# Second token half of the post-mix RMS statistic: split-precision sums, and the placement of the mean among the first FFN products

A Trainium2 kernel in Tile, reviewed for correctness before it was run.

## The reference

~~~python
import jax, jax.numpy as jnp
from jax import lax
import numpy as np
D_MODEL = 1024
BATCH = 1
SEQ = 512
DEPTH = 1
CHUNK = 64
PLE_DIM = 256
EPS = 1e-6
D_SGU = 1024
SGU_BLOCK = 128
SGU_HEADS = 8
SGU_HEAD_DIM = D_SGU // SGU_HEADS
D_CONV = 1024
CONV_WIDTH = 31
D_POOL = 1024
POOL_WINDOWS = (2, 4, 8, 16)
POOL_GROUPS = len(POOL_WINDOWS)
POOL_GROUP_DIM = D_POOL // POOL_GROUPS
N_BRANCH = 3
D_IN = 2 * D_SGU + 2 * D_CONV + D_POOL + N_BRANCH * D_MODEL
SPLITS = (2 * D_SGU, 2 * D_SGU + 2 * D_CONV, 2 * D_SGU + 2 * D_CONV + D_POOL)
D_FF = -(-8 * D_MODEL // (3 * 256)) * 256
kernel_name = "hybrid_sgu_conformer_pool_block"
def rms_norm(x, g):
    xf = x.astype(jnp.float32)
    y = xf * lax.rsqrt(jnp.mean(xf * xf, axis=-1, keepdims=True) + EPS)
    return (y * g.astype(jnp.float32)).astype(x.dtype)
def layer_norm(x, g, b):
    xf = x.astype(jnp.float32)
    mu = jnp.mean(xf, axis=-1, keepdims=True)
    xc = xf - mu
    var = jnp.mean(xc * xc, axis=-1, keepdims=True)
    y = xc * lax.rsqrt(var + EPS) * g.astype(jnp.float32) + b.astype(jnp.float32)
    return y.astype(x.dtype)
def sgu_mask():
    c = jnp.arange(SGU_BLOCK) // CHUNK
    return c[None, :] <= c[:, None]
def spatial_gating(z, w_s, b_s, g_v, b_v):
    u, v = jnp.split(z, 2, axis=-1)
    v = layer_norm(v, g_v, b_v)
    bsz, s, _ = v.shape
    nb = s // SGU_BLOCK
    v = v.reshape(bsz, nb, SGU_BLOCK, SGU_HEADS, SGU_HEAD_DIM)
    w = jnp.where(sgu_mask()[None], w_s, jnp.zeros_like(w_s))
    mixed = jnp.einsum('hij,bnjhc->bnihc', w, v) + b_s.T[None, None, :, :, None]
    return u * mixed.reshape(bsz, s, D_SGU)
def conformer_conv(z, w_dw, b_dw, g_ln, b_ln):
    a, gate = jnp.split(z, 2, axis=-1)
    h = a * jax.nn.sigmoid(gate)
    h = lax.conv_general_dilated(
        h, w_dw, window_strides=(1,), padding=((CONV_WIDTH - 1, 0),),
        dimension_numbers=('NWC', 'WIO', 'NWC'),
        feature_group_count=D_CONV) + b_dw
    h = layer_norm(h, g_ln, b_ln)
    return jax.nn.silu(h)
def multiscale_pool(z, w_pool, s_pool):
    bsz, s, _ = z.shape
    zf = z.astype(jnp.float32)
    cs = jnp.cumsum(zf, axis=1)
    t = jnp.arange(1, s + 1, dtype=jnp.float32)
    outs = []
    for gi, w in enumerate(POOL_WINDOWS):
        sl = slice(gi * POOL_GROUP_DIM, (gi + 1) * POOL_GROUP_DIM)
        c = cs[..., sl]
        prev = jnp.pad(c[:, :s - w], ((0, 0), (w, 0), (0, 0)))
        cnt = jnp.minimum(t, float(w))[None, :, None]
        outs.append((c - prev) / cnt - zf[..., sl])
    pooled = jnp.stack(outs, axis=2).astype(z.dtype)
    mixed = jnp.einsum('bsgc,gcd->bsgd', pooled, w_pool)
    return mixed.reshape(bsz, s, D_POOL) * s_pool
def setup_inputs(seed: int = 0) -> dict:
    key = jax.random.key(seed)
    ks = jax.random.split(key, 32)
    f32 = jnp.float32
    def nrm(k, shape, scale):
        return jax.random.normal(k, shape, f32) * scale
    def gain(k, shape):
        return 1.0 + 0.05 * jax.random.normal(k, shape, f32)
    L = DEPTH
    return {
        "x": nrm(ks[0], (BATCH, SEQ, D_MODEL), 1.0),
        "p": nrm(ks[1], (DEPTH, BATCH, SEQ, PLE_DIM), 1.0),
        "g_mix_pre": gain(ks[2], (L, D_MODEL)),
        "w_in": nrm(ks[3], (L, D_MODEL, D_IN), D_MODEL ** -0.5),
        "w_sgu_s": nrm(ks[4], (L, SGU_HEADS, SGU_BLOCK, SGU_BLOCK), SGU_BLOCK ** -0.5),
        "b_sgu_s": 1.0 + 0.1 * jax.random.normal(ks[5], (L, SGU_HEADS, SGU_BLOCK), f32),
        "g_sgu_v": gain(ks[6], (L, D_SGU)),
        "b_sgu_v": nrm(ks[7], (L, D_SGU), 0.02),
        "w_sgu_out": nrm(ks[8], (L, D_SGU, D_MODEL), D_SGU ** -0.5),
        "w_dw": nrm(ks[9], (L, CONV_WIDTH, 1, D_CONV), CONV_WIDTH ** -0.5),
        "b_dw": nrm(ks[10], (L, D_CONV), 0.02),
        "g_conv_ln": gain(ks[11], (L, D_CONV)),
        "b_conv_ln": nrm(ks[12], (L, D_CONV), 0.02),
        "w_conv_out": nrm(ks[13], (L, D_CONV, D_MODEL), D_CONV ** -0.5),
        "w_pool": nrm(ks[14], (L, POOL_GROUPS, POOL_GROUP_DIM, POOL_GROUP_DIM), POOL_GROUP_DIM ** -0.5),
        "s_pool": 1.0 + 0.1 * jax.random.normal(ks[15], (L, D_POOL), f32),
        "w_pool_out": nrm(ks[16], (L, D_POOL, D_MODEL), D_POOL ** -0.5),
        "w_out": nrm(ks[17], (L, D_MODEL, D_MODEL), D_MODEL ** -0.5),
        "g_mix_post": gain(ks[18], (L, D_MODEL)),
        "g_ffn_pre": gain(ks[19], (L, D_MODEL)),
        "w_ffn_in": nrm(ks[20], (L, D_MODEL, 2 * D_FF), D_MODEL ** -0.5),
        "w_ffn_out": nrm(ks[21], (L, D_FF, D_MODEL), D_FF ** -0.5),
        "g_ffn_post": gain(ks[22], (L, D_MODEL)),
        "w_ple": nrm(ks[23], (L, PLE_DIM, D_MODEL), PLE_DIM ** -0.5),
        "w_ple_gate": nrm(ks[24], (L, D_MODEL, D_MODEL), D_MODEL ** -0.5),
    }
def reference(x, p, g_mix_pre, w_in, w_sgu_s, b_sgu_s, g_sgu_v, b_sgu_v, w_sgu_out,
              w_dw, b_dw, g_conv_ln, b_conv_ln, w_conv_out, w_pool, s_pool, w_pool_out,
              w_out, g_mix_post, g_ffn_pre, w_ffn_in, w_ffn_out, g_ffn_post,
              w_ple, w_ple_gate):
    h = x
    bsz, s, _ = x.shape
    for i in range(DEPTH):
        hn = rms_norm(h, g_mix_pre[i])
        proj = hn @ w_in[i]
        z_sgu, z_conv, z_pool, z_gate = jnp.split(proj, SPLITS, axis=-1)
        br_a = spatial_gating(jax.nn.gelu(z_sgu), w_sgu_s[i], b_sgu_s[i],
                              g_sgu_v[i], b_sgu_v[i]) @ w_sgu_out[i]
        br_b = conformer_conv(z_conv, w_dw[i], b_dw[i],
                              g_conv_ln[i], b_conv_ln[i]) @ w_conv_out[i]
        br_c = multiscale_pool(z_pool, w_pool[i], s_pool[i]) @ w_pool_out[i]
        gates = jax.nn.sigmoid(z_gate).reshape(bsz, s, N_BRANCH, D_MODEL)
        merged = gates[:, :, 0] * br_a + gates[:, :, 1] * br_b + gates[:, :, 2] * br_c
        h = h + rms_norm(merged @ w_out[i], g_mix_post[i])
        hn = rms_norm(h, g_ffn_pre[i])
        f_gate, f_up = jnp.split(hn @ w_ffn_in[i], 2, axis=-1)
        f = (jax.nn.silu(f_gate) * f_up) @ w_ffn_out[i]
        h = h + rms_norm(f, g_ffn_post[i])
        h = h + jax.nn.sigmoid(h @ w_ple_gate[i]) * (p[i] @ w_ple[i])
    return h
_drawn_inputs = setup_inputs
def setup_inputs(seed=0):
    import zlib
    import numpy as np
    out = dict(_drawn_inputs(seed))
    spreads = {}
    factors = {'g_sgu_v': 3.367, 'b_sgu_v': 8.0, 'b_dw': 3.926, 'g_conv_ln': 2.706, 'b_conv_ln': 8.0}
    for name, (base, spread) in spreads.items():
        noise = np.random.default_rng([zlib.crc32(name.encode()), seed]).standard_normal(out[name].shape)
        drawn = base * np.exp(spread * noise) if base else spread * noise
        out[name] = __import__('jax').numpy.asarray(drawn.astype(out[name].dtype))
    for name, factor in factors.items():
        out[name] = (out[name] * factor).astype(out[name].dtype)
    return out
~~~

## The kernel before

This version passed the check below.

~~~python
from contextlib import ExitStack, contextmanager
import concourse.bass as bass
import concourse.tile as tile
from concourse import mybir
from concourse._compat import with_exitstack
F32 = mybir.dt.float32
F32R = mybir.dt.float32r
BF16 = mybir.dt.bfloat16
I32 = mybir.dt.int32
AF = mybir.ActivationFunctionType
ALU = mybir.AluOpType
PSUM = bass.MemoryType.PSUM
P = 128
T = 512
H = 256
D = 1024
KT = D // P
NB = T // P
Q = 32
NQ = P // Q
WIDTH = 31
DFF = 2816
FT = DFF // P
EPS = 1e-6
WINDOWS = (2, 4, 8, 16)
GROUPS = (0, 1, 2, 3)
RSQRT_SEED = 1597404670.0
RSQRT_C1, RSQRT_C2, RSQRT_S = 1.50821101, 0.50740908, 0.375 ** 0.2
HALVES = (slice(0, H), slice(H, T))
FULL = slice(0, T)
VECS = (
    "g_mix_pre", "b_dw", "g_conv_ln", "b_conv_ln", "s_pool",
    "g_mix_post", "g_ffn_pre", "g_ffn_post", "b_sgu_s",
)
N_VEC = len(VECS) * KT
N_RAW = 3
N_FIRST = 2 * N_RAW * P
N_WARM = 8
TAPS = (4, 4, 5, 2, 5)
TAPS_U = 4
X_AHEAD = (1, 2, 4, 8, 8, 8, 8, 8)
DMA_K = 5
STAT_K, STAT_A, STAT_H = 3, 14, 7
K_HALF = 3
MIX_CUT = ((0,), (1,))
MIX_SUM = (0, 1)
PLE_STAT = 2
PLE_CUT = {4: (0,), 5: (1,), 6: (2, 3, 4, 5, 6, 7)}
class InOrder:
    def __init__(self, tc):
        self.tc, self.on = tc, False
    def engine(self, engine):
        order = self
        class Engine:
            def __getattr__(self, name):
                op = getattr(engine, name)
                def call(*args, **kw):
                    inst = op(*args, **kw)
                    return order.tc.keep_in_program_order(inst) if order.on else inst
                return call
        return Engine()
    @contextmanager
    def __call__(self, on=True):
        was, self.on = self.on, on
        yield
        self.on = was
@with_exitstack
def hybrid_block(
    ctx: ExitStack,
    tc: tile.TileContext,
    xT, pT, vecs, gb_v, w_first, w_sgu, w_mix, w_pool, w_ffn_in, w_ffn_out, w_ple, w_ple_gate, out,
):
    nc = tc.nc
    order = InOrder(tc)
    dve, act_e = order.engine(nc.vector), order.engine(nc.scalar)
    pe_order = InOrder(tc)
    pe = pe_order.engine(order.engine(nc.tensor))
    dram = ctx.enter_context(tc.tile_pool(name="dram", bufs=KT, space=bass.MemoryType.DRAM))
    const = ctx.enter_context(tc.tile_pool(name="const", bufs=1))
    stream = ctx.enter_context(tc.tile_pool(name="stream", bufs=3))
    wide = ctx.enter_context(tc.tile_pool(name="wide", bufs=2))
    act = ctx.enter_context(tc.tile_pool(name="act", bufs=8))
    tmp = ctx.enter_context(tc.tile_pool(name="tmp", bufs=6))
    stat = ctx.enter_context(tc.tile_pool(name="stat", bufs=2))
    psum = ctx.enter_context(tc.tile_pool(name="psum", bufs=7, space=PSUM))
    def bank(name):
        return psum.tile([P, T], F32, tag="ps", name=name)
    def wide_tile(name):
        return wide.tile([P, KT, T], F32, tag="wide", name=name)
    def slot(tag, name, dt=F32R, shape=(2, T)):
        return act.tile([P, *shape], dt, tag=tag, name=name, bufs=6 if tag == "tm" else 8)
    def t2(name, n=T):
        return tmp.tile([P, n], F32, tag="t2", name=name)
    def row(name):
        return stat.tile([P, T], F32, tag="row", name=name)
    vec = const.tile([P, N_VEC + WIDTH * KT], F32, name="vec")
    x_all = wide_tile("x_all")
    first_all = wide.tile([P, KT * T], F32, tag="wide", name="first_all")
    first_raw = []
    def first_cuts(k):
        return ((0, 2 * P), (2 * P, N_FIRST)) if k == 0 else ((0, N_FIRST),)
    nc.scalar.dma_start(out=vec[:, :N_VEC], in_=vecs[:, :N_VEC])
    x_ahead = 0
    for k in range(KT):
        if k < 5:
            first_raw.append(first_all[:, k * N_FIRST:(k + 1) * N_FIRST])
        else:
            first_raw.append(slot("hn", "first_raw", F32, (D,))[:, :N_FIRST])
        while x_ahead < X_AHEAD[k]:
            nc.sync.dma_start(out=x_all[:, x_ahead], in_=xT[:, x_ahead])
            x_ahead += 1
        for c0, c1 in first_cuts(k):
            nc.sync.dma_start(out=first_raw[k][:, c0:c1], in_=w_first[k][:, c0:c1])
    def col(name, k):
        i = VECS.index(name) * KT + k
        return vec[:, i:i + 1]
    def tap(k, j):
        i = N_VEC + k * WIDTH + j
        return vec[:, i:i + 1]
    mean_mat = const.tile([P, P], F32R, name="mean_mat")
    dve.memset(mean_mat.bitcast(F32), 1.0 / D)
    warm = const.tile([P, 1], F32, name="warm")
    act_e.copy(warm, mean_mat.bitcast(F32)[:, :1])
    warm_up = const.tile([P, T], BF16, name="warm_up")
    dve.memset(warm_up, 0.0)
    ps = psum.tile([P, T], F32, tag="pst", name="ps_warm", bufs=1)
    for n in N_WARM * (T,) + (H,):
        pe.matmul(ps[:, :n], lhsT=warm_up[:, :P], rhs=warm_up[:, :n], start=True, stop=True)
    cnt_i = const.tile([P, WINDOWS[-1]], I32, name="cnt_i")
    nc.gpsimd.iota(cnt_i, pattern=[[1, WINDOWS[-1]]], base=1, channel_multiplier=0)
    rcnt = const.tile([P, WINDOWS[-1]], F32, name="rcnt")
    dve.tensor_copy(rcnt, cnt_i)
    dve.reciprocal(rcnt, rcnt)
    def split(hi, lo, src):
        act_e.copy(hi, src)
        dve.tensor_tensor(out=lo, in0=src, in1=hi, op=ALU.subtract)
    def split_scaled(hi, lo, src, scale):
        act_e.activation(out=hi, in_=src, func=AF.Copy, scale=scale)
        dve.scalar_tensor_tensor(out=lo, in0=src, scalar=scale, in1=hi,
                                       op0=ALU.mult, op1=ALU.subtract)
    def split_dma(hi, lo, src):
        act_e.copy(hi, src)
        act_e.activation(out=lo, in_=src, func=AF.Copy, scale=-1.0)
        nc.gpsimd.dma_start(out=lo, in_=src, accum_op=ALU.add)
    class Weights:
        AHEAD = 2
        def __init__(self):
            self.todo, self.ready, self.split = [], [], split_dma
        def add(self, src, tag=None):
            self.todo.append((src, tag))
        def _next(self):
            src, tag = self.todo.pop(0)
            n = src.shape[1]
            raw = stream.tile([P, D], F32, tag="raw", name="raw")
            nc.sync.dma_start(out=raw[:, :n], in_=src)
            if tag is None:
                hi = stream.tile([P, D], F32R, tag="hi", name="hi")
                lo = stream.tile([P, D], F32R, tag="lo", name="lo")
            else:
                hi = slot(tag, "w_hi", shape=(D,))
                lo = slot(tag, "w_lo", shape=(D,))
            self.split(hi[:, :n], lo[:, :n], raw[:, :n])
            self.ready.append((hi, lo))
        def ahead(self, n):
            while self.todo and len(self.ready) < n:
                self._next()
        def get(self, ahead=AHEAD):
            self.ahead(1)
            got = self.ready.pop(0)
            self.ahead(ahead)
            return got
    weights = Weights()
    def mm3(out, wh, wl, xh, xl, first, last):
        pe.matmul(out, lhsT=wh, rhs=xh, start=first, stop=False)
        pe.matmul(out, lhsT=wh, rhs=xl, start=False, stop=False)
        pe.matmul(out, lhsT=wl, rhs=xh, start=False, stop=last)
    def blk(w, k):
        return w[:, k * P:(k + 1) * P]
    def product(ps, w, acts, hs=FULL, k0=0, last=True, between=None):
        hi, lo = w
        for i, a in enumerate(acts):
            if between and 2 * i == len(acts):
                between()
            mm3(ps[:, hs], blk(hi, i), blk(lo, i), a[:, 0, hs], a[:, 1, hs],
                k0 + i == 0, last and i == len(acts) - 1)
    def product_k_outer(banks, blocks, acts, hs, ks=range(KT), started=False, between=None):
        done = 0
        for k in ks:
            for w, x in ((0, 0), (1, 0), (0, 1)):
                for ps, block in zip(banks, blocks):
                    if between:
                        between(done)
                    done += 1
                    pe.matmul(ps[:, hs], lhsT=blk(block[w], k), rhs=acts[k][:, x, hs],
                              start=k == w == x == 0 and not started,
                              stop=k == len(acts) - 1 and x == 1)
    background = []
    def drain(n):
        for _ in range(min(n, len(background))):
            with order():
                background.pop(0)()
    def rsqrt(y, a, t):
        dve.tensor_scalar(out=y.bitcast(I32), in0=a.bitcast(I32), scalar1=-0.5,
                          scalar2=RSQRT_SEED, op0=ALU.mult, op1=ALU.add)
        dve.tensor_tensor(out=t, in0=y, in1=y, op=ALU.mult)
        dve.scalar_tensor_tensor(out=t, in0=t, scalar=-RSQRT_C2 * RSQRT_S, in1=a,
                                 op0=ALU.mult, op1=ALU.mult)
        dve.scalar_tensor_tensor(out=y, in0=t, scalar=RSQRT_C1 * RSQRT_S, in1=y,
                                 op0=ALU.add, op1=ALU.mult)
        third_order(y, a, t)
    def table_rsqrt(y, a, t):
        table_guess(y, a)
        third_order(y, a, t)
    def table_guess(y, a):
        act_e.activation(out=y, in_=a, func=AF.Abs_reciprocal_sqrt, scale=RSQRT_S ** -2)
    def load_table(func):
        act_e.activation(out=warm, in_=mean_mat.bitcast(F32)[:, :1], func=func)
    def third_order(y, a, t):
        dve.tensor_tensor(out=t, in0=y, in1=y, op=ALU.mult)
        dve.tensor_tensor(out=t, in0=t, in1=a, op=ALU.mult)
        dve.scalar_tensor_tensor(out=t, in0=t, scalar=-10.0 / 3.0 * RSQRT_S ** 2, in1=t,
                                 op0=ALU.add, op1=ALU.mult)
        dve.scalar_tensor_tensor(out=y, in0=t, scalar=5.0 * RSQRT_S ** 4, in1=y,
                                 op0=ALU.add, op1=ALU.mult)
    def channel_mean(sums, halves=None):
        ps = psum.tile([P, T], F32, tag="pst", name="ps_stat", bufs=1)
        ps = ps[:, :sums.shape[1]]
        if halves is None:
            pe.matmul(ps, lhsT=mean_mat.bitcast(F32), rhs=sums, start=True, stop=True)
        else:
            for i, half in enumerate(halves):
                pe.matmul(ps, lhsT=mean_mat, rhs=half, start=i == 0, stop=i == 1)
        return ps
    def split_sums(sums):
        halves = [tmp.tile([P, T], F32R, tag="t2", name="sum_half") for _ in range(2)]
        split(*halves, sums)
        return halves
    def inv_rms(sums, y, halves=None, rsqrt=rsqrt):
        rsqrt(y, channel_mean(sums, halves), t2("rs_t", sums.shape[1]))
    def square(src, name="sq"):
        sq = t2(name, src.shape[1])
        act_e.activation(out=sq, in_=src, func=AF.Square)
        return sq
    def add_square(sums, src, i, engine):
        if i == 0:
            act_e.activation(out=sums, in_=src, func=AF.Square)
        else:
            add_sq(sums, square(src), i, engine)
    def add_sq(sums, sq, i, engine):
        if i == 1:
            dve.scalar_tensor_tensor(out=sums, in0=sq, scalar=EPS * D / P, in1=sums,
                                     op0=ALU.add, op1=ALU.add)
        else:
            engine.tensor_tensor(out=sums, in0=sums, in1=sq, op=ALU.add)
    C_U, C_V, C_A, C_G, C_P, C_M = 0, 8, 16, 24, 32, 40
    S_SGU, S_CONV, S_POOL, S_OUT = 64, 72, 80, 88
    N_HALF = 2
    N_PAIR = 3
    def add_mix(*blocks):
        for b in blocks:
            weights.add(w_mix[b])
    for k in range(N_RAW, KT):
        add_mix(C_A + k, C_G + k)
    add_mix(*range(C_V, C_V + 8))
    weights.add(w_sgu, "tm")
    add_mix(*range(C_U, C_U + 8))
    SGU_LAG = 6
    for n in range(KT + SGU_LAG):
        if n < KT:
            add_mix(C_M + n)
        if n >= SGU_LAG:
            add_mix(S_SGU + n - SGU_LAG)
    for g in GROUPS:
        add_mix(C_P + 2 * g, C_P + 2 * g + 1)
        if 0 < g < GROUPS[-1]:
            weights.add(w_pool[g - 1])
    POOL_LAG = 3
    for n in range(KT + POOL_LAG):
        if n < KT:
            add_mix(C_M + 16 + n)
        if n == 0:
            weights.add(w_pool[GROUPS[-2]])
        if n == POOL_LAG:
            weights.add(w_pool[GROUPS[-1]])
        if n >= POOL_LAG:
            add_mix(S_POOL + n - POOL_LAG)
    add_mix(*range(C_M + 8, C_M + 16))
    add_mix(*range(S_CONV, S_CONV + KT))
    for n in range(KT):
        weights.add(w_mix[S_OUT + n], "tm" if KT - N_HALF <= n < KT - 1 else None)
    for b in range(2 * FT):
        weights.add(w_ffn_in[b], "br" if b < 4 else "tm" if 6 <= b < 9 else None)
    ffn_out_cuts = ((0, 8), (8, 15), (15, 22))
    N_LAST = 3
    def add_out(n, c):
        c0, c1 = ffn_out_cuts[c]
        weights.add(w_ffn_out[n][:, c0 * P:c1 * P])
    for n in range(KT - 2):
        for c in range(3):
            add_out(n, c)
    for n, c in ((KT - 2, 0), (KT - 1, 0), (KT - 2, 1), (KT - 2, 2)):
        add_out(n, c)
    weights.add(pT, "hn")
    weights.add(w_ple[0], "hn")
    add_out(KT - 1, 1)
    add_out(KT - 1, 2)
    weights.add(w_ple[1], "hn")
    for n in range(KT):
        weights.add(w_ple_gate[n], "hn" if n == 0 else None)
    xg = [slot("br", f"xg{k}") for k in range(KT)]
    x_sums = row("x_sums")
    first = []
    for k in range(KT):
        if k < 7:
            pair = [slot("cv" if k < 4 else "tm", "first", shape=(D,)) for _ in range(2)]
        else:
            pair = [stream.tile([P, D], F32R, tag=t, name=t) for t in ("hi", "lo")]
        first.append([w[:, :N_FIRST] for w in pair])
    def x_high(k):
        act_e.activation(out=xg[k][:, 0], in_=x_all[:, k], func=AF.Copy, scale=col("g_mix_pre", k))
    def x_low(k):
        dve.scalar_tensor_tensor(out=xg[k][:, 1], in0=x_all[:, k], scalar=col("g_mix_pre", k),
                                 in1=xg[k][:, 0], op0=ALU.mult, op1=ALU.subtract)
    def w_split(k):
        for c0, c1 in first_cuts(k):
            hi, lo = (w[:, c0:c1] for w in first[k])
            (split_dma if k >= DMA_K else split)(hi, lo, first_raw[k][:, c0:c1])
    def x_square(k):
        add_square(x_sums, x_all[:, k], k, dve)
    h_conv = [slot("cv", f"h_conv{i}", F32) for i in range(4)]
    acc = [slot("cv", f"acc{i}", F32) for i in range(4)]
    def h_of(k):
        return h_conv[k // 2][:, k % 2, :]
    def acc_of(k):
        return acc[k // 2][:, k % 2, :]
    def conv_first(k):
        dve.tensor_scalar(out=acc_of(k), in0=h_of(k), scalar1=tap(k, WIDTH - 1),
                                    scalar2=col("b_dw", k), op0=ALU.mult, op1=ALU.add)
    def conv_tap(k, s):
        dve.scalar_tensor_tensor(
            out=acc_of(k)[:, s:], in0=h_of(k)[:, :T - s], scalar=tap(k, WIDTH - 1 - s),
            in1=acc_of(k)[:, s:], op0=ALU.mult, op1=ALU.add)
    def conv_add(k):
        if k == 1:
            nc.gpsimd.tensor_tensor(out=conv_sum, in0=acc_of(0), in1=acc_of(1), op=ALU.add)
        elif k > 1:
            nc.gpsimd.tensor_tensor(out=conv_sum, in0=conv_sum, in1=acc_of(k), op=ALU.add)
    def queue_conv(k):
        background.append(lambda: conv_first(k))
        for s in range(1, WIDTH):
            background.append(lambda s=s: conv_tap(k, s))
        background.append(lambda: conv_add(k))
    def glu(k, ps_a, ps_g, scale=None):
        sig = t2("sig")
        src = ps_g
        if scale is not None:
            dve.tensor_tensor(out=sig, in0=ps_g, in1=scale, op=ALU.mult)
            src = sig
        act_e.activation(out=sig, in_=src, func=AF.Sigmoid)
        if scale is not None:
            dve.tensor_tensor(out=sig, in0=sig, in1=scale, op=ALU.mult)
        dve.tensor_tensor(out=h_of(k), in0=ps_a, in1=sig, op=ALU.mult)
        queue_conv(k)
    hn = [slot("hn", f"hn{k}") for k in range(KT)]
    x_inv = row("x_inv")
    conv_sum = row("conv_sum")
    banks = [bank("ps_first") for _ in range(2 * N_RAW)]
    def first_product(k, passes, js=range(2 * N_RAW)):
        for w, a in passes:
            for j in js:
                pe.matmul(banks[j], lhsT=blk(first[k][w], j), rhs=xg[k][:, a],
                          start=k == 0 and w == a == 0, stop=k == KT - 1 and w == 1)
    passes = ((0, 0), (0, 1), (1, 0))
    with order():
        (c0, c1), cut = first_cuts(0)
        hi, lo = (w[:, c0:c1] for w in first[0])
        dve.tensor_copy(hi, first_raw[0][:, c0:c1])
        x_high(0)
        dve.tensor_tensor(out=lo, in0=first_raw[0][:, c0:c1], in1=hi, op=ALU.subtract)
        x_low(0)
        hi, lo = (w[:, slice(*cut)] for w in first[0])
        split(hi, lo, first_raw[0][:, slice(*cut)])
        first_product(0, passes, range(c1 // P))
        first_product(0, passes, range(c1 // P, 2 * N_RAW))
        x_square(0)
        x_high(1)
        w_split(1)
        x_low(1)
        x_square(1)
        x_square(2)
        first_product(1, passes)
        x_high(2)
        w_split(2)
        x_low(2)
        for k in range(3, 6):
            x_square(k)
        first_product(2, passes)
        x_high(3)
        w_split(3)
        for k in range(6, KT):
            x_square(k)
        x_low(3)
        for k in (4, 5):
            x_high(k)
            w_split(k)
            if k == 4:
                x_halves = split_sums(x_sums)
            x_low(k)
        first_product(3, passes[:2])
        ps_x = channel_mean(x_sums, x_halves)
        first_product(3, passes[2:])
        for k in range(4, KT):
            if k >= 6:
                x_high(k)
                w_split(k)
        weights.ahead(2)
        weights.split = split
        rsqrt(x_inv, ps_x, t2("rs_t"))
        x_low(6)
        x_low(7)
        low = None
        for i in range(KT):
            t = t2("nrm")
            dve.scalar_tensor_tensor(out=t, in0=x_all[:, i], scalar=col("g_mix_pre", i),
                                     in1=x_inv, op0=ALU.mult, op1=ALU.mult)
            act_e.copy(hn[i][:, 0], t)
            if low:
                low()
            low = lambda i=i, t=t: dve.tensor_tensor(out=hn[i][:, 1], in0=t, in1=hn[i][:, 0],
                                                     op=ALU.subtract)
        low()
        for k in range(4, KT):
            first_product(k, passes)
    nc.sync.dma_start(out=vec[:, N_VEC:], in_=vecs[:, N_VEC:])
    for k in range(N_RAW):
        glu(k, banks[2 * k], banks[2 * k + 1], x_inv)
    for k in range(N_RAW, KT):
        pair = []
        for _ in range(2):
            ps = bank("ps_ag")
            w = weights.get()
            with order():
                product(ps, w, hn)
            pair.append(ps)
            drain(TAPS[0])
        glu(k, *pair)
    def natural(dst, evacuate, taps):
        for c in range(2):
            banks = [bank("ps_nat") for _ in range(NB)]
            for kk in range(4):
                hi, lo = weights.get()
                for b in range(NB):
                    if b == NB // 2:
                        yield c, kk, 0
                    ts = slice(b * P, (b + 1) * P)
                    for j in range(2):
                        k = 2 * kk + j
                        a = hn[k]
                        ws = slice(j * T, (j + 1) * T)
                        pe.matmul(banks[b], lhsT=a[:, 0, ts], rhs=hi[:, ws],
                                         start=k == 0, stop=False)
                        pe.matmul(banks[b], lhsT=a[:, 1, ts], rhs=hi[:, ws],
                                         start=False, stop=False)
                        pe.matmul(banks[b], lhsT=a[:, 0, ts], rhs=lo[:, ws],
                                         start=False, stop=k == KT - 1)
                drain(taps)
                if kk == 3:
                    for b in range(NB):
                        evacuate(dst, b, c, banks[b])
                yield c, kk, 1
    def blocks_of(t):
        return t.rearrange("p a b -> p (a b)").rearrange("p (g n a) -> p n g a", n=NB, a=Q)
    def of_head(t, h):
        return t[:, h]
    def grouped(t):
        return t.rearrange("p (g a) -> p g a", a=Q)
    v_tile = wide_tile("v_all")
    v_all = blocks_of(v_tile)
    v_stats = const.tile([P, NB, 2, 6], F32, name="v_stats")
    def v_gelu(dst, b, c, ps):
        v = dst[:, b, c * T // Q:(c + 1) * T // Q]
        act_e.activation(out=v, in_=grouped(ps), func=AF.Gelu_apprx_tanh)
        dve.bn_stats(out=v_stats[:, b, c, :], in_=v)
    g_bc = slot("tm", "g_bc", F32, (D,))
    nc.sync.dma_start(out=g_bc, in_=gb_v[0:1, :].broadcast_to([P, D]))
    b_bc = slot("tm", "b_bc", F32, (D,))
    nc.sync.dma_start(out=b_bc, in_=gb_v[1:2, :].broadcast_to([P, D]))
    for _ in natural(v_all, v_gelu, TAPS[1]):
        pass
    mv = const.tile([P, NB, 2], F32, name="v_mv")
    for b in range(NB):
        dve.bn_aggr(out=mv[:, b, :], in_=v_stats[:, b])
    v_a = const.tile([P, NB], F32, name="v_a")
    v_y = const.tile([P, NB], F32, name="v_y")
    v_t = const.tile([P, NB], F32, name="v_t")
    dve.tensor_scalar(out=v_a, in0=mv[:, :, 1], scalar1=EPS, scalar2=None, op0=ALU.add)
    rsqrt(v_y, v_a, v_t)
    def v_norm(b):
        dve.tensor_scalar(out=v_all[:, b], in0=v_all[:, b], scalar1=mv[:, b, 0:1],
                                scalar2=v_y[:, b:b + 1], op0=ALU.subtract, op1=ALU.mult)
    def v_gain(b):
        dve.tensor_tensor(out=v_all[:, b], in0=v_all[:, b], in1=grouped(g_bc), op=ALU.mult)
        nc.gpsimd.tensor_tensor(out=v_all[:, b], in0=v_all[:, b], in1=grouped(b_bc), op=ALU.add)
    background[:0] = [lambda f=f, b=b: f(b) for b in range(NB) for f in (v_norm, v_gain)]
    sg_hi, sg_lo = weights.get()
    for w in (sg_hi, sg_lo):
        masked = w.rearrange("p (h i) -> p h i", h=KT)
        dve.memset(masked[64:128, :, 0:64].bitcast(F32), 0.0)
    u_tile = wide_tile("u_all")
    u_all = blocks_of(u_tile)
    def u_gelu(dst, b, c, ps):
        act_e.activation(out=dst[:, b, c * T // Q:(c + 1) * T // Q], in_=grouped(ps),
                         func=AF.Gelu_apprx_tanh)
    sgu_T = [None] * KT
    def mix_head(h):
        cs = slice(h * P, (h + 1) * P)
        vs = slot("tm", "v_split")
        split(vs[:, 0], vs[:, 1], of_head(v_tile, h))
        ps = bank("ps_mix")
        mm3(ps, sg_hi[:, cs], sg_lo[:, cs], vs[:, 0], vs[:, 1], True, True)
        gated, corners = t2("gated"), t2("corners")
        sgu_T[h] = slot("br", f"sgu{h}")
        with order():
            dve.scalar_tensor_tensor(out=gated, in0=ps, scalar=col("b_sgu_s", h),
                                     in1=of_head(u_tile, h), op0=ALU.add, op1=ALU.mult)
            dve.transpose(out=corners, in_=gated)
        home = dram.tile([P, T], F32, name="home")
        for i in range(NQ):
            nc.sync.dma_start(
                out=home[:, i * P:(i + 1) * P].rearrange("(q a) f -> a q f", q=NQ),
                in_=corners[i * Q:(i + 1) * Q].rearrange("a (q f) -> a q f", q=NQ))
        nc.sync.dma_start(out=sgu_T[h][:, 1].bitcast(F32), in_=home)
    def split_head(h):
        hi, lo = sgu_T[h][:, 0], sgu_T[h][:, 1]
        with order():
            act_e.copy(hi, lo.bitcast(F32))
        dve.tensor_tensor(out=lo, in0=lo.bitcast(F32), in1=hi, op=ALU.subtract)
    heads = {(1, 0): ((), (0,)), (1, 1): ((), (1,)), (2, 1): ((), (2,)),
             (3, 0): ((0,), ()), (3, 1): ((1,), (3,))}
    for c, kk, behind in natural(u_all, u_gelu, 0):
        pe_order.on = c == 1 or kk == 3
        done, mixed = heads.get((kk, behind), ((), ())) if c == 1 else ((), ())
        for h in done:
            split_head(h)
        for h in mixed:
            mix_head(h)
        if behind:
            drain(TAPS_U)
    pe_order.on = False
    merged = wide_tile("merged")
    def gate_tile(dst, taps, between=None):
        ps = bank("ps_gate")
        w = weights.get()
        half = KT // 2 if between else KT
        product(ps, w, hn[:half], last=not between)
        if between:
            between()
            product(ps, [h[:, half * P:] for h in w], hn[half:], k0=half)
        act_e.activation(out=dst, in_=ps, func=AF.Sigmoid)
        drain(taps)
    def branch_tile(acts, taps):
        ps = bank("ps_br")
        product(ps, weights.get(), acts)
        drain(taps)
        return ps
    for n in range(KT + SGU_LAG):
        if n < KT:
            gate_tile(merged[:, n, :], TAPS[2])
        if n < SGU_LAG:
            for h in ((), (2,), (3,), (4,), (5, 6), (7,))[n]:
                split_head(h)
            for h in ((4,), (5, 6), (7,), (), (), ())[n]:
                mix_head(h)
        else:
            i = n - SGU_LAG
            ps = branch_tile(sgu_T, TAPS[2])
            gate = merged[:, i, :].rearrange("p (n i b) -> p i n b", n=NB, i=NQ)
            dve.tensor_tensor(out=gate, in0=ps.rearrange("p (i n b) -> p i n b", n=NB, i=NQ),
                              in1=gate, op=ALU.mult)
    z_all = wide_tile("z_all")
    pool_T = [None] * KT
    pooled = [None] * 4
    def pool_windows(gi):
        w = WINDOWS[gi]
        z = z_all[:, 2 * gi:2 * gi + 2, :]
        cur, d = z, 1
        while d < w:
            nxt = slot("tm", "win", F32)
            nc.gpsimd.tensor_tensor(out=nxt[:, :, d:], in0=cur[:, :, d:], in1=cur[:, :, :T - d], op=ALU.add)
            nc.gpsimd.tensor_copy(nxt[:, :, :d], cur[:, :, :d])
            cur, d = nxt, 2 * d
        head = rcnt[:, None, :w].broadcast_to([P, 2, w])
        dve.tensor_tensor(out=cur[:, :, :w], in0=cur[:, :, :w], in1=head, op=ALU.mult)
        dve.tensor_tensor(out=cur[:, :, :w], in0=cur[:, :, :w], in1=z[:, :, :w], op=ALU.subtract)
        dve.scalar_tensor_tensor(out=cur[:, :, w:], in0=cur[:, :, w:], scalar=1.0 / w,
                                       in1=z[:, :, w:], op0=ALU.mult, op1=ALU.subtract)
        hi = slot("tm", "pl_hi")
        lo = slot("tm", "pl_lo")
        split(hi, lo, cur)
        pooled[gi] = hi, lo
    def pool_map(gi):
        wh, wl = weights.get()
        hi, lo = pooled[gi]
        for j in range(2):
            n = 2 * gi + j
            ps = bank("ps_pool")
            for k in range(2):
                s = slice(k * 256 + j * P, k * 256 + (j + 1) * P)
                mm3(ps, wh[:, s], wl[:, s], hi[:, k], lo[:, k], k == 0, k == 1)
            pool_T[n] = slot("br", f"pool{n}")
            split_scaled(pool_T[n][:, 0], pool_T[n][:, 1], ps, col("s_pool", n))
    for g in GROUPS:
        for n in (2 * g, 2 * g + 1):
            ps = bank("ps_z")
            product(ps, weights.get(), hn)
            act_e.copy(z_all[:, n, :], ps)
            drain(TAPS[3])
        pool_windows(g)
        if 0 < g < GROUPS[-1]:
            pool_map(g - 1)
    gates = []
    maps = {0: lambda: pool_map(GROUPS[-2]), POOL_LAG: lambda: pool_map(GROUPS[-1])}
    for n in range(KT + POOL_LAG):
        if n < KT:
            gates.append(t2("gate"))
            gate_tile(gates[n], TAPS[4], maps.get(n))
        if n == KT + POOL_LAG - 1:
            drain(len(background))
            conv_halves = split_sums(conv_sum)
        if n >= POOL_LAG:
            i = n - POOL_LAG
            ps = branch_tile(pool_T, TAPS[4])
            t = t2("br")
            dve.tensor_tensor(out=t, in0=ps, in1=gates[i], op=ALU.mult)
            nc.gpsimd.tensor_tensor(out=merged[:, i, :], in0=merged[:, i, :], in1=t, op=ALU.add)
    ps_mu = channel_mean(conv_sum, conv_halves)
    var_sum = row("var_sum")
    conv_inv = row("conv_inv")
    conv_T = [slot("br", f"conv{k}") for k in range(KT)]
    def ln_center(k):
        dve.tensor_tensor(out=acc_of(k), in0=acc_of(k), in1=ps_mu, op=ALU.subtract)
        add_square(var_sum, acc_of(k), k, dve)
    def ln_out(k):
        a = acc_of(k)
        dve.tensor_tensor(out=a, in0=a, in1=conv_inv, op=ALU.mult)
        act_e.activation(out=a, in_=a, func=AF.Silu, scale=col("g_conv_ln", k), bias=col("b_conv_ln", k))
        split(conv_T[k][:, 0], conv_T[k][:, 1], a)
    for k in range(KT):
        ln_center(k)
    inv_rms(var_sum, conv_inv, split_sums(var_sum))
    for k in range(KT):
        ln_out(k)
    gate_b = wide_tile("gate_b")
    for n in range(KT):
        gate_tile(gate_b[:, n, :], 0)
    mix_T = [slot("hn", f"mix{k}") for k in range(KT)]
    for n in range(KT):
        ps = branch_tile(conv_T, 0)
        t = t2("br")
        dve.tensor_tensor(out=t, in0=ps, in1=gate_b[:, n, :], op=ALU.mult)
        dve.tensor_tensor(out=t, in0=t, in1=merged[:, n, :], op=ALU.add)
        split(mix_T[n][:, 0], mix_T[n][:, 1], t)
    o_all = wide_tile("o_all")
    h_all = wide_tile("h_all")
    for k in range(0, KT, 2):
        nc.sync.dma_start(out=h_all[:, k:k + 2], in_=xT[:, k:k + 2])
    class Residual:
        def __init__(self, o, hs, y, dst, scale):
            self.o, self.hs, self.y, self.dst, self.scale = o, hs, y, dst, scale
            self.low = None
        def tile(self, k, hs=None):
            hs = hs or self.hs
            d, s, h = self.dst[k], self.scale(k), h_all[:, k, hs]
            t = self.o[:, k, hs]
            dve.tensor_tensor(out=t, in0=t, in1=self.y[:, hs], op=ALU.mult)
            self.flush()
            dve.tensor_tensor(out=h, in0=h, in1=t, op=ALU.add)
            act_e.activation(out=d[:, 0, hs], in_=h, func=AF.Copy, scale=s)
            self.low = lambda: dve.scalar_tensor_tensor(
                out=d[:, 1, hs], in0=h, scalar=s, in1=d[:, 0, hs], op0=ALU.mult, op1=ALU.subtract)
        def flush(self):
            if self.low:
                self.low()
            self.low = None
    hg = [slot("cv", f"hg{k}") for k in range(KT)]
    o_sums = row("o_sums")
    h_sums = row("h_sums")
    h_inv = row("h_inv")
    def mix_tile(n, w, hs, between=None):
        ps = bank("ps_o")
        product(ps, w, mix_T, hs, between=between)
        sq = None
        if n == 0:
            act_e.activation(out=o_sums[:, hs], in_=ps[:, hs], func=AF.Square)
        else:
            sq = square(ps[:, hs], "o_sq")
        act_e.activation(out=o_all[:, n, hs], in_=ps[:, hs], func=AF.Copy, scale=col("g_mix_post", n))
        return sq
    def add_mixed(sq, n, hs):
        if n:
            add_sq(o_sums[:, hs], sq, n, dve)
    def ffn_gain(k):
        return col("g_ffn_pre", k)
    def square_h(k, hs):
        sq = o_all[:, k, hs] if k else h_sums[:, hs]
        act_e.activation(out=sq, in_=h_all[:, k, hs], func=AF.Square)
    def add_h(k, hs):
        if k:
            add_sq(h_sums[:, hs], o_all[:, k, hs], k, dve)
    lo_half, hi_half = HALVES
    with order():
        load_table(AF.Abs_reciprocal_sqrt)
        for n in range(KT - N_HALF):
            sq = mix_tile(n, weights.get(2), FULL)
            add_mixed(sq, n, FULL)
            weights.ahead((3, 4, 6, 7, 8, 8)[n])
        late = [weights.get(0) for _ in range(N_HALF)]
        blocks = [weights.get(0) for _ in range(2 * N_PAIR)]
        for i in range(N_HALF):
            n = KT - N_HALF + i
            add_mixed(mix_tile(n, late[i], lo_half), n, lo_half)
        o_inv = t2("o_inv")
        res = Residual(o_all, lo_half, o_inv, hg, ffn_gain)
        sqs = []
        def add_next():
            if sqs:
                add_mixed(*sqs.pop(0), hi_half)
        for i in range(N_HALF):
            n = KT - N_HALF + i
            mean = (lambda: inv_rms(o_sums[:, lo_half], o_inv[:, lo_half],
                                    rsqrt=table_rsqrt)) if i == 0 else None
            sqs.append((mix_tile(n, late[i], hi_half, mean), n))
            for k in MIX_CUT[i]:
                res.tile(k)
                if k in MIX_SUM:
                    add_next()
        banks = [bank("ps_f") for _ in range(2 * N_PAIR)]
        def mean_ahead(done):
            if done == STAT_A:
                ps_o, y, t = channel_mean(o_sums[:, hi_half]), o_inv[:, hi_half], t2("rs_t", H)
                table_guess(y, ps_o)
                res.tile(K_HALF - 1)
                third_order(y, ps_o, t)
        product_k_outer(banks, blocks, hg, lo_half, range(1), between=mean_ahead)
        for k in range(K_HALF):
            res.tile(k, hi_half)
        for k in range(K_HALF, KT):
            res.tile(k, FULL)
            square_h(k - K_HALF, FULL)
            if k > K_HALF:
                add_h(k - K_HALF - 1, FULL)
        res.flush()
        for k in range(KT - K_HALF, KT):
            square_h(k, FULL)
        for k in range(KT - K_HALF - 1, KT):
            add_h(k, FULL)
        h_halves = split_sums(h_sums)
        weights.ahead(2)
        product_k_outer(banks, blocks, hg, lo_half, range(1, K_HALF))
        product_k_outer(banks, blocks, hg, hi_half, range(K_HALF), started=True)
        product_k_outer(banks, blocks, hg, FULL, range(K_HALF, STAT_H))
        inv_rms(h_sums, h_inv, h_halves)
        product_k_outer(banks, blocks, hg, FULL, range(STAT_H, KT))
    f_T = []
    def swiglu(ps_g, ps_u):
        i = len(f_T)
        g = t2("silu")
        dve.tensor_tensor(out=g, in0=ps_g, in1=h_inv, op=ALU.mult)
        act_e.activation(out=g, in_=g, func=AF.Silu)
        f = t2("f")
        dve.tensor_tensor(out=f, in0=ps_u, in1=h_inv, op=ALU.mult)
        dve.tensor_tensor(out=f, in0=f, in1=g, op=ALU.mult)
        d = slot("hn" if i < 8 else "br" if i < 16 else "tm", f"f{i}")
        f_T.append(d)
        split(d[:, 0], d[:, 1], f)
    def ffn_tile(ahead=2):
        ps = bank("ps_f")
        product(ps, weights.get(ahead), hg)
        return ps
    with order():
        pair = [ffn_tile(0)]
        swiglu(banks[0], banks[1])
        pair.append(ffn_tile(1))
        swiglu(banks[2], banks[3])
        weights.ahead(2)
        swiglu(banks[4], banks[5])
        swiglu(*pair)
    for i in range(N_PAIR + 1, FT):
        swiglu(ffn_tile(), ffn_tile())
    o2_all = wide_tile("o2_all")
    h2 = [slot("cv", f"h2_{k}") for k in range(KT)]
    f_sums = row("f_sums")
    def evacuate(ps, n):
        add_square(f_sums, ps, n, dve)
        act_e.activation(out=o2_all[:, n], in_=ps, func=AF.Copy, scale=col("g_ffn_post", n))
    def ffn_out(ps, n, c, w):
        c0, c1 = ffn_out_cuts[c]
        product(ps, w, f_T[c0:c1], FULL, c0, c1 == FT)
    for n in range(KT - 2):
        ps = bank("ps_fo")
        for c in range(3):
            ffn_out(ps, n, c, weights.get())
        evacuate(ps, n)
    ple = [slot("br", f"ple{i}", F32) for i in range(4)]
    def ple_product(n, w, p, hs=FULL, between=None):
        ps = bank("ps_ple")
        for k in range(2):
            s = slice((2 * (n % 4) + k) * P, (2 * (n % 4) + k + 1) * P)
            ts = slice(k * T + hs.start, k * T + hs.stop)
            for i, (a, b) in enumerate(((0, 0), (0, 1), (1, 0))):
                pe.matmul(ps[:, hs], lhsT=w[a][:, s], rhs=p[b][:, ts],
                          start=k == i == 0, stop=k == 1 and i == 2)
                if between and i == 2:
                    between()
                    between = None
        return ps
    def gate_of(ps, hs):
        g = t2("pg", hs.stop - hs.start)
        act_e.activation(out=g, in_=ps[:, hs], func=AF.Sigmoid)
        return g
    def finish(g, n, hs, embedded):
        dve.tensor_tensor(out=g, in0=g, in1=embedded[:, hs], op=ALU.mult)
        dve.tensor_tensor(out=g, in0=g, in1=h_all[:, n, hs], op=ALU.add)
        nc.sync.dma_start(out=out[:, n, hs], in_=g)
    with order():
        load_table(AF.Abs_reciprocal_sqrt)
        ps, ps_last = bank("ps_fo"), bank("ps_fo")
        ffn_out(ps, KT - 2, 0, weights.get(2))
        ffn_out(ps_last, KT - 1, 0, weights.get(1))
        w = weights.get(1)
        ffn_out(ps, KT - 2, 1, w)
        weights.ahead(3)
        w = weights.get(2)
        ffn_out(ps, KT - 2, 2, w)
        p_w, w_ple_0 = weights.get(0), weights.get(0)
        weights.ahead(3)
        evacuate(ps, KT - 2)
        last = [weights.get(0), weights.get(0)]
        weights.ahead(3)
        ffn_out(ps_last, KT - 1, 1, last[0])
        weights.ahead(4)
        ffn_out(ps_last, KT - 1, 2, last[1])
        evacuate(ps_last, KT - 1)
        f_halves = split_sums(f_sums)
        w_ple_1 = weights.get(0)
        blocks = [weights.get(0) for _ in range(N_LAST)]
        f_inv = t2("f_inv")
        res = Residual(o2_all, FULL, f_inv, h2, lambda k: 1.0)
        for n in range(KT - 1):
            ps = ple_product(n, w_ple_1 if n >= 4 else w_ple_0, p_w, FULL,
                             (lambda: inv_rms(f_sums, f_inv, f_halves, table_rsqrt))
                             if n == PLE_STAT else None)
            act_e.copy(ple[n // 2][:, n % 2], ps)
            for k in PLE_CUT.get(n, ()):
                res.tile(k)
        res.flush()
        banks = [bank("ps_pg") for _ in range(N_LAST)]
        product_k_outer(banks, blocks, h2, FULL)
        weights.ahead(2)
        for n in range(N_LAST):
            finish(gate_of(banks[n], FULL), n, FULL, ple[n // 2][:, n % 2])
        for n in range(N_LAST, KT - 1):
            ps = bank("ps_pg")
            product(ps, weights.get(), h2)
            finish(gate_of(ps, FULL), n, FULL, ple[n // 2][:, n % 2])
        ps = bank("ps_pg")
        product(ps, weights.get(), h2)
        gates = [gate_of(ps, hs) for hs in HALVES]
        for g, hs in zip(gates, HALVES):
            finish(g, KT - 1, hs, ple_product(KT - 1, w_ple_1, p_w, hs))
def _blocks(w):
    k, n = w.shape
    return w.reshape(k // P, P, n // P, P).transpose(2, 1, 0, 3).reshape(n // P, P, k)
def _wide_blocks(w):
    return w.reshape(4, 2, P, 2, T).transpose(3, 0, 2, 1, 4).reshape(8, P, D)
def _arrays(x, p, g_mix_pre, w_in, w_sgu_s, b_sgu_s, g_sgu_v, b_sgu_v, w_sgu_out, w_dw, b_dw,
            g_conv_ln, b_conv_ln, w_conv_out, w_pool, s_pool, w_pool_out, w_out, g_mix_post,
            g_ffn_pre, w_ffn_in, w_ffn_out, g_ffn_post, w_ple, w_ple_gate):
    import numpy as np
    def per_channel(a):
        return a.reshape(KT, P).T
    named = {
        "g_mix_pre": g_mix_pre, "b_dw": b_dw, "g_conv_ln": g_conv_ln, "b_conv_ln": b_conv_ln,
        "s_pool": s_pool, "g_mix_post": g_mix_post, "g_ffn_pre": g_ffn_pre,
        "g_ffn_post": g_ffn_post, "b_sgu_s": b_sgu_s,
    }
    taps = w_dw[0, :, 0, :].reshape(WIDTH, KT, P).transpose(2, 1, 0).reshape(P, KT * WIDTH)
    w_in = w_in[0]
    both = w_ffn_in[0].reshape(D, 2, FT, P).transpose(0, 2, 1, 3).reshape(D, 2 * DFF)
    return {
        "xT": x[0].T.reshape(KT, P, T).transpose(1, 0, 2),
        "pT": p[0, 0].T.reshape(2, P, T).transpose(1, 0, 2).reshape(P, 2 * T),
        "vecs": np.concatenate([per_channel(named[n][0]) for n in VECS] + [taps], axis=1),
        "gb_v": np.concatenate([g_sgu_v, b_sgu_v], axis=0),
        "w_first": w_in[:, 2 * D:4 * D].reshape(KT, P, 2, KT, P)[:, :, :, :N_RAW]
        .transpose(0, 1, 3, 2, 4).reshape(KT, P, N_FIRST),
        "w_sgu": w_sgu_s[0].transpose(2, 0, 1).reshape(P, D),
        "w_mix": np.concatenate(
            [_wide_blocks(w_in[:, :D]), _wide_blocks(w_in[:, D:2 * D]), _blocks(w_in[:, 2 * D:])]
            + [_blocks(w[0]) for w in (w_sgu_out, w_conv_out, w_pool_out, w_out)], axis=0),
        "w_pool": w_pool[0].reshape(4, 2, P, 256).transpose(0, 2, 1, 3).reshape(4, P, 512),
        "w_ffn_in": _blocks(both),
        "w_ffn_out": _blocks(w_ffn_out[0]),
        "w_ple": w_ple[0].reshape(2, P, 2, 4, P).transpose(2, 1, 3, 0, 4).reshape(2, P, D),
        "w_ple_gate": _blocks(w_ple_gate[0]),
    }
def kernel(**inputs):
    import numpy as np
    import concourse.bacc as bacc
    from concourse.bass_utils import run_bass_kernel_spmd
    nc = bacc.Bacc("TRN2", target_bir_lowering=False, num_devices=1)
    arrays, args = {}, {}
    for name, a in _arrays(**inputs).items():
        a = np.ascontiguousarray(a)
        arrays[f"in_{name}"] = a
        args[name] = nc.dram_tensor(f"in_{name}", a.shape, mybir.dt.from_np(a.dtype), kind="ExternalInput").ap()
    args["out"] = nc.dram_tensor("out_dram", (P, KT, T), F32, kind="ExternalOutput").ap()
    with tile.TileContext(nc, schedule_with_timeline_sim=True) as tc:
        hybrid_block(tc, **args)
    r = run_bass_kernel_spmd(nc, [arrays], core_ids=[0])
    got = np.asarray(r.results[0]["out_dram"])
    return np.ascontiguousarray(got.transpose(1, 0, 2).reshape(D, T).T).reshape(1, T, D)
~~~

## The change

The channel mean of `o_sums` for the second token half was one fp32 matmul against `mean_mat`. The change splits those sums into two float32r tiles as soon as the last square is added, so that the mean becomes two float32r matmuls, as the means of `x_sums`, `conv_sum`, `var_sum`, `h_sums` and `f_sums` already do. `split_sums` now sizes its tiles from its argument so that it can serve a half. `STAT_A` moves the mean later among the first FFN products, giving the split time to finish without holding up the tensor engine.

~~~diff
--- before.py
+++ after.py
@@ -39,9 +39,9 @@
 TAPS = (4, 4, 5, 2, 5)
 TAPS_U = 4
 X_AHEAD = (1, 2, 4, 8, 8, 8, 8, 8)
 DMA_K = 5
-STAT_K, STAT_A, STAT_H = 3, 14, 7
+STAT_K, STAT_A, STAT_H = 3, 20, 7
 K_HALF = 3
 MIX_CUT = ((0,), (1,))
 MIX_SUM = (0, 1)
 PLE_STAT = 2
@@ -231,9 +231,9 @@
             for i, half in enumerate(halves):
                 pe.matmul(ps, lhsT=mean_mat, rhs=half, start=i == 0, stop=i == 1)
         return ps
     def split_sums(sums):
-        halves = [tmp.tile([P, T], F32R, tag="t2", name="sum_half") for _ in range(2)]
+        halves = [tmp.tile([P, sums.shape[1]], F32R, tag="t2", name="sum_half") for _ in range(2)]
         split(*halves, sums)
         return halves
     def inv_rms(sums, y, halves=None, rsqrt=rsqrt):
         rsqrt(y, channel_mean(sums, halves), t2("rs_t", sums.shape[1]))
@@ -720,9 +720,9 @@
             n = KT - N_HALF + i
             add_mixed(mix_tile(n, late[i], lo_half), n, lo_half)
         o_inv = t2("o_inv")
         res = Residual(o_all, lo_half, o_inv, hg, ffn_gain)
-        sqs = []
+        sqs, hi_halves = [], []
         def add_next():
             if sqs:
                 add_mixed(*sqs.pop(0), hi_half)
         for i in range(N_HALF):
@@ -733,12 +733,14 @@
             for k in MIX_CUT[i]:
                 res.tile(k)
                 if k in MIX_SUM:
                     add_next()
+                    if not sqs and i:
+                        hi_halves += split_sums(o_sums[:, hi_half])
         banks = [bank("ps_f") for _ in range(2 * N_PAIR)]
         def mean_ahead(done):
             if done == STAT_A:
-                ps_o, y, t = channel_mean(o_sums[:, hi_half]), o_inv[:, hi_half], t2("rs_t", H)
+                ps_o, y, t = channel_mean(o_sums[:, hi_half], hi_halves), o_inv[:, hi_half], t2("rs_t", H)
                 table_guess(y, ps_o)
                 res.tile(K_HALF - 1)
                 third_order(y, ps_o, t)
         product_k_outer(banks, blocks, hg, lo_half, range(1), between=mean_ahead)
~~~

## The check

The check is the build for the chip, then a run in the instruction-level simulator with its race detector on. The run must end, and the outputs must be finite and agree with the reference within bounds. The ways it can end:

A. it passes
B. a data race: two accesses to the same memory (SBUF, PSUM or DRAM) that nothing orders, a PSUM bank conflict among them
C. a semaphore race: a wait that different increments can meet, or an increment or clear that is not ordered with a wait and can change what the wait sees
D. deadlock or hang: instructions wait on each other for ever, whether the build finds the cycle, the simulator stops, or the run times out
E. NaN or inf turns up in an output or on the way
F. wrong values: finite, but they differ from the reference by more than the check allows
G. a read of memory that was never written or still holds another tile's data, or an access out of bounds
H. the build refuses the kernel: no space, an operand or instruction that the hardware rules do not allow, or a check of the builder such as low-precision accumulation
I. the chip stops the program with an error

## The review, before the run

**Placement of the mean (least trusted).** `mean_ahead(done)` acts only on `if done == STAT_A`, and `STAT_A` is now 20. It is passed to one call: `product_k_outer(banks, blocks, hg, lo_half, range(1), between=mean_ahead)`.

In that function `done` starts at 0 and rises by one per matmul. The trip count is `ks` × 3 passes × banks. `range(1)` gives 1, the tuple `((0, 0), (1, 0), (0, 1))` gives 3, and `2 * N_PAIR` with `N_PAIR = 3` gives 6 banks. `blocks` also has 6 entries, so the `zip` does not change the count. `between(done)` therefore sees 0 to 17. The old value 14 was inside that range, and 20 is not. The later `product_k_outer` calls pass no `between`, and each call starts its own `done`. The body of `mean_ahead` is never traced.

Three things go missing:
- `table_guess(y, ps_o)` and `third_order(y, ps_o, t)` on `o_inv[:, hi_half]`. The only other writer of `o_inv` is the `mean` lambda, which writes `lo_half`.
- `res.tile(K_HALF - 1)`, which is `res.tile(2)` over `lo_half`. `MIX_CUT` covers only 0 and 1, and the loop after the products calls `res.tile(k, hi_half)` for k below 3. `hg[2][:, :, lo_half]` is never written, and `h_all[:, 2, lo_half]` never gets its residual.
- the `channel_mean` that would have read `hi_halves`.

**Who reads the missing data.** Directly after the products, `res.tile(0, hi_half)` runs `dve.tensor_tensor(out=t, in0=t, in1=self.y[:, hs], op=ALU.mult)` with `hs = hi_half`. That reads columns 256 to 511 of `o_inv`. `o_inv` is a `t2` tile in a pool of 6 slots that has cycled through many full-width tiles. Its slot is claimed by the `lo_half` write, so the other 256 columns still belong to an earlier tile. The simulator refuses such a read.

A second read has the same fault. `product_k_outer(banks, blocks, hg, lo_half, range(1, K_HALF))` streams `hg[2][:, x, lo_half]`, in a `cv` slot that earlier held conv data. No semaphore helps, because there is no write to wait for.

**Could it end as finite wrong values or NaN instead?** Only if the read were let through. Old `t2` contents would give wrong residuals, and never-written bytes would give NaN. The ownership check comes before either.

**Split of the sums.** `if not sqs and i` is true once. At i = 1, `mix_tile(7)` has been appended and `add_next()` has popped it. By then squares 0 to 5 were added over `FULL`, 6 at i = 0 and 7 at i = 1, so `o_sums[:, hi_half]` is complete. Safe.

**Shapes and dtypes.** `[P, sums.shape[1]]` is 512 for the existing callers, which pass full rows, and 256 here. The tag's slot is sized to its largest tile. ACT copying to F32R and DVE subtracting is the existing `split`. Safe.

**Slots.** `o_inv`, two halves and, if it were traced, `rs_t` make 4 of 6 `t2` slots. Untraced, the halves have no matmul reader and can be released after the split. No slot cycle was found.

**PSUM.** The six `ps_f` banks fit the 7 of tag `ps`. `pst` is used serially, and the untraced mean removes one use. In `channel_mean` the halves would use `start=i == 0, stop=i == 1`, which is correct. `start` on k = 0 still happens for `lo_half`, and the `hi_half` call with `started=True` is unchanged from the passing version. Safe.

**Ordering and semaphores.** All of these are generated by the framework from traced accesses. `res.low` left pending from `res.tile(1)` is flushed by the next `res.tile`. Safe.

**Scope.** `hi_halves +=` is in `hybrid_block` itself, and the closure only reads it, so there is no Python scoping error.

Chances: A 2%, B 1%, C 1%, D 2%, E 6%, F 4%, G 81%, H 2%, I 1%.

Forecast: G.

## The result

The version read memory that it had not written, or went out of bounds.

~~~text
RuntimeError: Attempt to read data for sbuf tensor o_inv_4193 (id: 533) accessed memory that's potentially conflicting with
  - o_sq_3996 (line 93, id: 503)
~~~

## The repair

A later version passed the same check. Against the failing version:

~~~diff
--- before.py
+++ after.py
@@ -40,7 +40,7 @@
 TAPS_U = 4
 X_AHEAD = (1, 2, 4, 8, 8, 8, 8, 8)
 DMA_K = 5
-STAT_K, STAT_A, STAT_H = 3, 20, 7
+STAT_K, STAT_A, STAT_H = 3, 22, 7
 K_HALF = 3
 MIX_CUT = ((0,), (1,))
 MIX_SUM = (0, 1)
@@ -232,7 +232,12 @@
                 pe.matmul(ps, lhsT=mean_mat, rhs=half, start=i == 0, stop=i == 1)
         return ps
     def split_sums(sums):
-        halves = [tmp.tile([P, sums.shape[1]], F32R, tag="t2", name="sum_half") for _ in range(2)]
+        n = sums.shape[1]
+        if n == T:
+            halves = [tmp.tile([P, T], F32R, tag="t2", name="sum_half") for _ in range(2)]
+        else:
+            both = tmp.tile([P, 2, n], F32R, tag="t2", name="sum_half")
+            halves = [both[:, i] for i in range(2)]
         split(*halves, sums)
         return halves
     def inv_rms(sums, y, halves=None, rsqrt=rsqrt):
@@ -743,7 +748,7 @@
                 table_guess(y, ps_o)
                 res.tile(K_HALF - 1)
                 third_order(y, ps_o, t)
-        product_k_outer(banks, blocks, hg, lo_half, range(1), between=mean_ahead)
+        product_k_outer(banks, blocks, hg, lo_half, range(K_HALF - 1), between=mean_ahead)
         for k in range(K_HALF):
             res.tile(k, hi_half)
         for k in range(K_HALF, KT):
@@ -758,7 +763,7 @@
             add_h(k, FULL)
         h_halves = split_sums(h_sums)
         weights.ahead(2)
-        product_k_outer(banks, blocks, hg, lo_half, range(1, K_HALF))
+        product_k_outer(banks, blocks, hg, lo_half, range(K_HALF - 1, K_HALF))
         product_k_outer(banks, blocks, hg, hi_half, range(K_HALF), started=True)
         product_k_outer(banks, blocks, hg, FULL, range(K_HALF, STAT_H))
         inv_rms(h_sums, h_inv, h_halves)
~~~

## Which parts matter

Each of these was run through the same check:

- the repair without its part at lines 43 to 43 (from `STAT_K, STAT_A, STAT_H = 3, 20, 7`) of the failing version: passed the check
- the repair without its part at lines 235 to 235 (from `halves = [tmp.tile([P, sums.shape[1]], F32R, tag="t2", name="sum_half"`) of the failing version: passed the check
- only the part of the repair at lines 746 to 746 (from `product_k_outer(banks, blocks, hg, lo_half, range(1), between=mean_ahe`) of the failing version: gave wrong values ("output 0 (1, 512, 1024): relative error 8.630e-02 (under 2e-2 is asked for); farthest at (0, 172, 232): -1.9217416048049927 for -0.7514451742172241")
- only the part of the repair at lines 761 to 761 (from `product_k_outer(banks, blocks, hg, lo_half, range(1, K_HALF))`) of the failing version: read memory that it had not written, or went out of bounds ("RuntimeError: Attempt to read data for sbuf tensor hg2_3881 (id: 481) accessed memory that's potentially conflicting with /   - h_conv2_150 (line 91, id: 44)")
- the repair without its part at lines 746 to 746 (from `product_k_outer(banks, blocks, hg, lo_half, range(1), between=mean_ahe`) of the failing version: read memory that it had not written, or went out of bounds ("RuntimeError: Attempt to read data for sbuf tensor hg2_3881 (id: 481) accessed memory that's potentially conflicting with /   - h_conv2_150 (line 91, id: 44)")
- the repair without its part at lines 761 to 761 (from `product_k_outer(banks, blocks, hg, lo_half, range(1, K_HALF))`) of the failing version: gave wrong values ("output 0 (1, 512, 1024): relative error 8.630e-02 (under 2e-2 is asked for); farthest at (0, 172, 232): -1.9217416048049927 for -0.7514451742172241")

## Why

**The fault.** `mean_ahead` does its work only on `if done == STAT_A`. The change sets `STAT_A` to 20 but leaves the only call that carries the hook as `product_k_outer(banks, blocks, hg, lo_half, range(1), between=mean_ahead)`. That call makes 1 × 3 × 6 = 18 matmuls, so `done` runs from 0 to 17. The old value 14 was reached; 20 never is, and the body is left out of the program without any complaint.

Two sets of writes vanish with it:
- `table_guess(y, ps_o)` and `third_order(y, ps_o, t)`, the only writers of `o_inv[:, hi_half]`;
- `res.tile(K_HALF - 1)`, the only writer of `hg[2]` over `lo_half`, and the only place where `h_all[:, 2, lo_half]` gets its residual.

**The message.** The next vector work is `res.tile(k, hi_half)` with k = 0. It multiplies by `self.y[:, hs]`, the unwritten half of `o_inv`. The `t2` slot went to `o_inv` at its `lo_half` write, and the other columns still belonged to an `o_sq` tile, hence `o_inv_4193` against `o_sq_3996`.

`hg[2]` is read too, but later. The low part of `hg[1]` in `lo_half` was still pending, and `res.tile(0, hi_half)` flushes it after its own multiply. The k = 1 matmuls need that low part, and they come before k = 2 on the in-order tensor engine. So the `o_inv` read has to come first.

The run with only the line-761 part agrees. There the call becomes `range(K_HALF - 1, K_HALF)`, no k = 1 matmuls stand in between, and the tool names `hg2_3881` against `h_conv2_150` instead. Both reads lack a writer.

**What repairs it.** The parts at lines 746 and 761 act as a pair.
- `range(K_HALF - 1)` at 746 gives 36 matmuls, so `done` reaches 35 and the hook fires during k = 1, before anything reads `hg[2]`. This restores the missing writes and so cures the fault. Without it, the rest of the repair still fails on `hg2_3881`.
- `range(K_HALF - 1, K_HALF)` at 761 keeps k = 1 from being added twice in `lo_half`. With 746 but without 761 the run ends with relative error 8.630e-02. The farthest element is token 172, inside `lo_half`, which fits the doubled term.

**What has nothing to do with it.** `STAT_A` = 22 and the single `[P, 2, n]` tile in `split_sums`. The repair passes without either one, so 20 is a good value once the range is longer and the two-tile split was sound. Leaving out both at once was not run, though nothing in the code makes one need the other. Putting `STAT_A` back to a value below 18 with the old ranges would also make the hook fire (not run).

## On a chip

By the code it would do harm on a chip too: nothing writes `o_inv[:, hi_half]`, so the residual would be scaled by whatever the slot held. `hg[2]` would stream old bytes, and `h_all[:, 2, lo_half]` would lack its residual whatever those bytes were. This rests on the code; no run on a chip is shown.

## The review in hindsight

The forecast was right in letter and cause. The step that decided it was multiplying out the trips of `product_k_outer`, 1 × 3 × 6, and setting 0 to 17 beside the new `STAT_A` of 20. The review then listed what the untraced body would have written and named a reader for `o_inv` and for `hg[2]`. It named the `o_inv` read that the tool reported, and the `hg[2]` read that two of the partial runs reported.

Its finding that `split_sums` on a half was safe also held: the repair without its `split_sums` part passed. No real flaw in the reasoning showed up. The one link it left unstated is why the `o_inv` read must precede the `hg[2]` read: the pending low part of `hg[1]` is flushed only after the `o_inv` multiply.

## What to carry to other kernels

When a hook fires on equality with a counter, compute the counter's range at the call that carries the hook each time either the constant or the loop's range changes. A value out of range drops the whole body silently, so list what that body writes and find the readers. When a range is moved from one accumulating call to the next, check that the calls together cover each k exactly once: here one overlapping k gave a relative error of 8.630e-02 with no other complaint.
